# A change to a kernel

A Trainium2 kernel in raw Bass. Each change is traced through the code before it is run; then its result is given, and at the end why.

## The inputs

From the reference program:

~~~python
D_MODEL = 2048
BATCH = 1
SEQ = 256
DEPTH = 1
CHUNK = 64
HEAD_DIM = 64
A_Q_HEADS = D_MODEL // 2 // HEAD_DIM
A_KV_HEADS = A_Q_HEADS // 8
A_GROUP = A_Q_HEADS // A_KV_HEADS
A_WINDOW = 128
A_WINDOW_CHUNKS = A_WINDOW // CHUNK
B_HEADS = D_MODEL // 2 // HEAD_DIM
B_LEFT_CHUNKS = 8
B_REL_CLIP = 256
T5_BUCKETS = 32
T5_MAX_DIST = 128
D_FF = -(-8 * D_MODEL // (3 * 256)) * 256
A_QW = A_Q_HEADS * HEAD_DIM
A_KVW = A_KV_HEADS * HEAD_DIM
B_W = B_HEADS * HEAD_DIM
IN_COLS = A_QW + 2 * A_KVW + 3 * B_W + 2 * D_MODEL
EPS = 1e-6
NEG = -1e30
kernel_name = 'hybrid_swa_sink_chunk_relbias_block'
_drawn_inputs = setup_inputs
def setup_inputs(seed: int = 0) -> dict:
    key = jax.random.key(seed)
    ks = jax.random.split(key, 17)
    def nrm(k, shape, scale):
        return jax.random.normal(k, shape, jnp.float32) * scale
    return {
        'x': nrm(ks[0], (BATCH, SEQ, D_MODEL), 1.0),
        'norm_mix_g': 1.0 + nrm(ks[1], (DEPTH, D_MODEL), 0.02),
        'w_in': nrm(ks[2], (DEPTH, D_MODEL, IN_COLS), D_MODEL ** -0.5),
        'q_norm_a': 1.0 + nrm(ks[3], (DEPTH, HEAD_DIM), 0.02),
        'k_norm_a': 1.0 + nrm(ks[4], (DEPTH, HEAD_DIM), 0.02),
        'sink_a': nrm(ks[5], (DEPTH, A_Q_HEADS), 1.0),
        't5_bias': nrm(ks[6], (T5_BUCKETS, A_Q_HEADS), 0.3),
        'q_norm_b': 1.0 + nrm(ks[7], (DEPTH, HEAD_DIM), 0.02),
        'k_norm_b': 1.0 + nrm(ks[8], (DEPTH, HEAD_DIM), 0.02),
        'rel_bias_b': nrm(ks[9], (DEPTH, B_HEADS, 2 * B_REL_CLIP + 1), 0.3),
        'w_branch_a': nrm(ks[10], (DEPTH, A_QW, D_MODEL), A_QW ** -0.5),
        'w_branch_b': nrm(ks[11], (DEPTH, B_W, D_MODEL), B_W ** -0.5),
        'w_out': nrm(ks[12], (DEPTH, D_MODEL, D_MODEL), D_MODEL ** -0.5),
        'norm_ffn_g': 1.0 + nrm(ks[13], (DEPTH, D_MODEL), 0.02),
        'w_ffn_gate': nrm(ks[14], (DEPTH, D_MODEL, D_FF), D_MODEL ** -0.5),
        'w_ffn_up': nrm(ks[15], (DEPTH, D_MODEL, D_FF), D_MODEL ** -0.5),
        'w_ffn_down': nrm(ks[16], (DEPTH, D_FF, D_MODEL), D_FF ** -0.5),
    }
def setup_inputs(seed=0):
    import zlib
    import numpy as np
    out = dict(_drawn_inputs(seed))
    spreads = {}
    factors = {'norm_mix_g': 8.0,
     'q_norm_a': 8.0,
     'k_norm_a': 8.0,
     'sink_a': 8.0,
     'q_norm_b': 8.0,
     'k_norm_b': 8.0,
     'norm_ffn_g': 3.788}
    for name, (base, spread) in spreads.items():
        noise = np.random.default_rng([zlib.crc32(name.encode()), seed]).standard_normal(out[name].shape)
        drawn = base * np.exp(spread * noise) if base else spread * noise
        out[name] = __import__('jax').numpy.asarray(drawn.astype(out[name].dtype))
    for name, factor in factors.items():
        out[name] = (out[name] * factor).astype(out[name].dtype)
    return out
~~~

## The kernel

This version passes the check below. Parts that the changes do not touch are left out, as marked.

~~~python
from contextlib import ExitStack
import numpy as np
import concourse.bass as bass
from concourse import mybir
F32 = mybir.dt.float32
F32R = mybir.dt.float32r
ACT = mybir.ActivationFunctionType
ALU = mybir.AluOpType
AX = mybir.AxisListType
P = 128
COLS = 512
GROUP = COLS // P
HD = 64
PIECE_KT = 2
CHUNK_KT = 4
RAW_SLOTS = 4
SPLIT_SLOTS = 4
BIAS_SLOTS = 4
FF_BLOCKS = 4
EPS = 1e-6
NEG = -1e30
REL = 384
ORIGIN = 255
class Job:
    def __init__(self, kind, n, weight, row0, col0, cols, kts, lhs, kt0, pair):
        self.kind = kind
# ... lines 27 to 30 left out
        self.lhs, self.kt0 = lhs, kt0
# ... lines 32 to 34 left out
        self.set = None
        self.slot = 0
        self.done = 0
        self.prev = self.before = None
# ... lines 39 to 47 left out
        j.set = a.set + (b.set - a.set) * i
    if deep:
        j.prev = stepped(a.prev, b.prev, i, False)
        j.before = stepped(a.before, b.before, i, False)
    return j
def plan(d, qa, kva, qb, dff):
    kt = d // P
    kb = qa // P
    jobs, segments = [], []
    turn = [0]
    def job(kind, n, weight, row0, col0, cols, kts, lhs, kt0, pair=None):
        if pair is None:
            pair = turn[0]
            turn[0] ^= 1
        jobs.append(Job(kind, n, weight, row0, col0, cols, kts, lhs, kt0, pair))
        return jobs[-1]
    b0 = qa + 2 * kva
    ga0 = b0 + 3 * qb
    job("kv", 0, "w_in", 0, qa, 2 * kva, kt, "x", 0)
    for n in range(qa // COLS):
        job("qk", n, "w_in", 0, n * COLS, COLS, kt, "x", 0)
    for n in range(2 * qb // COLS):
        job("qk", n + qa // COLS, "w_in", 0, b0 + n * COLS, COLS, kt, "x", 0)
    for n in range(qb // COLS):
        job("v", n, "w_in", 0, b0 + 2 * qb + n * COLS, COLS, kt, "x", 0)
    for n in range(d // COLS):
        job("ga", n, "w_in", 0, ga0 + n * COLS, COLS, kt, "x", 0)
    loops = []
# ... lines 76 to 81 left out
    turn[0] = 0
# ... lines 83 to 96 left out
    last_of, piece, sets = {}, 0, 0
    for a, j in enumerate(jobs):
        j.piece0 = piece
        piece += j.pieces
        j.prev = jobs[a - 1] if a else None
        j.before = last_of.get(j.pair)
        last_of[j.pair] = j
        if j.kind in ("qk", "kv", "bb", "out", "up"):
            j.set = sets
            sets += 1
    at = 0
    for start, width, count in loops:
        segments.append(jobs[at:start])
        segments.append((jobs[start:start + width], jobs[start + width:start + 2 * width], count))
        at = start + width * count
    segments.append(jobs[at:])
    return jobs, segments
def build(nc, x, norm_mix_g, w_in, q_norm_a, k_norm_a, sink_a, t5_bias, q_norm_b, k_norm_b, rel_bias_b,
          w_branch_a, w_branch_b, w_out, norm_ffn_g, w_ffn_gate, w_ffn_up, w_ffn_down, onehot, out):
    _, S, D = x.shape
    T = S // P
    KT = D // P
    NB = D // COLS
    QA, QB = w_branch_a.shape[1], w_branch_b.shape[1]
    KVA = (w_in.shape[2] - QA - 3 * QB - 2 * D) // 2
    HA = QA // HD
    KVH = KVA // HD
    PAIRS = QA // P
    NATT = 2 * PAIRS
    NH = COLS // HD
    NG = 2 * KT + 4
    HP = P // 2
    assert T == 2 and KVA == P and QA == QB and HA == t5_bias.shape[1] and S == 4 * HD
    jobs, segments = plan(D, QA, KVA, QB, w_ffn_gate.shape[2])
# ... lines 131 to 133 left out
    LAST_DOWN = jobs[-1].done
    with ExitStack() as ctx:
        top = [nc.sbuf_base + (-nc.sbuf_base) % 64]
        def take(nbytes):
            offset = top[0]
            top[0] += nbytes + (-nbytes) % 32
            return offset
        def at(name, shape, dt, offset):
            return nc.alloc_sbuf_tensor_at(name, shape, dt, offset=offset)
        def sb(name, shape, dt=F32):
            return at(name, shape, dt, take(int(np.prod(shape[1:])) * 4))
        def sem(name):
            return ctx.enter_context(nc.semaphore(name))
# ... lines 147 to 149 left out
        xT_hi = sb("xT_hi", [P, KT, S], F32R)
        xT_lo = sb("xT_lo", [P, KT, S], F32R)
# ... lines 152 to 154 left out
        squares = at("squares", [P, T, D], F32, o_oT)
# ... lines 156 to 169 left out
        x_rows = at("x_rows", [P, T, D], F32, o_gate)
# ... lines 171 to 176 left out
        staged = at("staged", [P, T, COLS], F32, o_stage + 2 * T * COLS * 4)
        ident = sb("ident", [P, P])
        mix_rows = sb("mix_rows", [KT, P])
        g_col = sb("g_col", [P, NG])
# ... lines 181 to 184 left out
        x_ss = sb("x_ss", [P, T])
# ... lines 186 to 202 left out
        table = nc.dram_tensor("bias_table_a", [HA, REL], F32, kind="Internal").ap()
        bank = [ctx.enter_context(nc.psum_tensor(f"bank{i}", [P, COLS], F32)) for i in range(8)]
        S_BANK, T_BANK = 4, 6
# ... lines 206 to 210 left out
        x_landed = [sem(f"x_landed{i}") for i in range(NB)]
        mix_landed = sem("mix_landed")
# ... lines 213 to 222 left out
        g_ready = sem("g_ready")
# ... lines 224 to 227 left out
        x_ss_ready = sem("x_ss_ready")
        x_rs_ready = sem("x_rs_ready")
        h_ss_ready = sem("h_ss_ready")
        h_sum_ready = sem("h_sum_ready")
        h_rs_ready = sem("h_rs_ready")
        x_turned = sem("x_turned")
        scaled_ready = sem("scaled_ready")
        scaled_hi = sem("scaled_hi")
        xT_ready = sem("xT_ready")
        heads_ready = sem("heads_ready")
        q_ss_ready = sem("q_ss_ready")
        q_rs_ready = sem("q_rs_ready")
        heads_normed = sem("heads_normed")
        turned = sem("turned")
# ... lines 242 to 261 left out
        mT_ready = sem("mT_ready")
# ... lines 263 to 270 left out
        def evacuated(j):
            return {"qk": lambda: (heads_ready, j.set + 1), "kv": lambda: (heads_ready, j.set + 1),
                    "v": lambda: (v_ready, j.n + 1), "ga": lambda: (ga_ready, j.n + 1),
                    "gb": lambda: (gb_open, T * (j.n + 1)), "ba": lambda: (branch_a_gated, T * (j.n + 1)),
                    "bb": lambda: (branch_b_gated, T * (j.n + 1)), "out": lambda: (h_ready, j.n + 1),
                    "gate": lambda: (gate_ready, T * (j.n + 1)), "up": lambda: (hidden_ready, j.n + 1),
                    "down": lambda: (h_added, j.done + 1)}[j.kind]()
        def staged_for(j):
            return {"qk": lambda: (heads_normed, j.set + 1), "kv": lambda: (heads_normed, j.set + 1),
                    "bb": lambda: (merged, j.n + 1), "out": lambda: (h_ready, j.n + 1),
                    "up": lambda: (hidden_ready, j.n + 1)}[j.kind]()
        def set_read(j):
            return {"qk": lambda: (qk_ready, T * (j.set + 1)), "kv": lambda: (qk_ready, T * (j.set + 1)),
                    "bb": lambda: (mT_ready, T * (j.n + 1)), "out": lambda: (scaled_ready, NB + j.n + 1),
                    "up": lambda: (fT_ready, T * (j.n + 1))}[j.kind]()
        def columns(j):
            return bass.ds(j.n * COLS, COLS) if not isinstance(j.n, int) else slice(j.n * COLS, (j.n + 1) * COLS)
        def groups(n):
            return bass.ds(n * GROUP, GROUP) if not isinstance(n, int) else slice(n * GROUP, (n + 1) * GROUP)
        def tokens(t):
            return slice(t * P, (t + 1) * P)
        def scores_of(tile, e, t):
            return tile[:, e, 0:2 * P] if t else tile[:, e, 2 * P:3 * P]
        def att_step(j, k, ahead):
            a = j.piece0 + k - ATT_PIECE0 - ahead
            return a if a >= 0 and isinstance(j.off, int) else -1
        def run(engine, do_job):
            for segment in segments:
                if isinstance(segment, list):
                    for j in segment:
                        do_job(j)
                else:
                    first, second, count = segment
                    with engine.Fori(0, count) as i:
                        for a, b in zip(first, second):
                            do_job(stepped(a, b, i))
        block = ctx.enter_context(nc.Block())
        @block.sync
        def _(sp):
            x_view = x[0].rearrange("(t p) d -> p t d", p=P)
            out_view = out[0].rearrange("(t p) d -> p t d", p=P)
            def load_chunk(j, q):
                c = j.piece0 // 2 + q
                slot = c % RAW_SLOTS
                if c >= RAW_SLOTS:
                    sp.wait_ge(lo_ready, 2 * (c - RAW_SLOTS) + 2 + j.off)
                w = weights[j.weight]
                rows = slice(j.row0 + q * CHUNK_KT * P, j.row0 + (q + 1) * CHUNK_KT * P)
                src = w[0, rows, bass.ds(j.col0, j.cols)].rearrange("(k p) n -> p k n", p=P)
                dst = raw[:, slot, 0:CHUNK_KT * j.cols].rearrange("p (k n) -> p k n", n=j.cols)
                if c == 0:
                    sp.dma_start(dst[:, 0:PIECE_KT, :], src[:, 0:PIECE_KT, :]).then_inc(first_landed, 16)
                    dst, src = dst[:, PIECE_KT:, :], src[:, PIECE_KT:, :]
                sp.dma_start(dst, src).then_inc(landed[slot], 16)
            def load_bias(i):
                b, n = i % 2, i // 2
                slot = i % BIAS_SLOTS
                if i >= BIAS_SLOTS:
                    sp.wait_ge(scores_read, i - BIAS_SLOTS + 1)
                if b:
                    src, pitch, origin = rel_bias_b, rel_bias_b.shape[2], (rel_bias_b.shape[2] - 1) // 2 - ORIGIN
# ... lines 332 to 335 left out
                for p0, key0, keys in parts:
                    rows = bass.AP(src.tensor, src.offset + 2 * n * pitch + origin + p0 + key0,
                                   [[1, HP], [pitch, 2], [1, keys]])
                    sp.dma_start(bias[p0:p0 + HP, slot, :, key0:key0 + keys], rows).then_inc(bias_landed[slot], 16)
            def do_job(j):
                for q in range(j.pieces // 2):
                    if j.prev is None:
                        cs = slice(q * COLS, (q + 1) * COLS)
                        sp.dma_start(x_rows[:, :, cs], x_view[:, :, cs]).then_inc(x_landed[q], 16)
                    load_chunk(j, q)
                    i = att_step(j, 2 * q, 6)
                    if i >= 0 and i // 2 < NATT:
                        if i == 0:
                            sp.wait_ge(table_stored, 16)
                            sp.wait_ge(masks_ready, 1)
                        load_bias(i // 2)
                if j.kind == "bb" and j.first:
                    sp.wait_ge(o_ready, NATT)
                    sp.dma_start(h[:], x_view).then_inc(h_landed, 16)
            sp.dma_start(mix_rows[:], norm_mix_g[0].rearrange("(k p) -> k p", p=P)).then_inc(mix_landed, 16)
            run(sp, do_job)
            for n in range(NB):
                cs = slice(n * COLS, (n + 1) * COLS)
                sp.wait_ge(h_added, LAST_DOWN - NB + n + 2)
                sp.dma_start(out_view[:, :, cs], h[:, :, cs]).then_inc(out_stored, 16)
            sp.wait_ge(out_stored, 16 * NB)
        @block.gpsimd
        def _(pool):
            steps = [0]
            def in_order(ins):
                steps[0] += 1
                ins.then_inc(pool_step, 1)
                pool.wait_ge(pool_step, steps[0])
            in_order(nc.gpsimd.memset(ident[:], 0.0))
            nc.gpsimd.affine_select(out=ident[:], in_=ident[:], compare_op=ALU.not_equal, fill=1.0, base=0,
                                    pattern=[[-1, P]], channel_multiplier=1).then_inc(ident_ready, 1)
            in_order(nc.gpsimd.memset(minus_half[:], -0.5))
            pool.dma_start(g_rows[0:KT, :], norm_ffn_g[0].rearrange("(k p) -> k p", p=P)).then_inc(g_landed, 16)
            for r, g in enumerate((q_norm_a, k_norm_a, q_norm_b, k_norm_b)):
                pool.dma_start(g_rows[KT + r:KT + r + 1, :],
# ... lines 376 to 379 left out
            def rsqrt(dst, mean, sums, n, width, ready):
                in_order(nc.gpsimd.tensor_scalar(mean, sums, 1.0 / n, EPS, ALU.mult, ALU.add))
                nc.gpsimd.tensor_tensor(dst, mean, minus_half[:, 0:width], ALU.pow).then_inc(ready, 1)
# ... lines 383 to 395 left out
        def _(act):
            A = nc.scalar.activation
            def split_hi(j, k):
                p = j.piece0 + k
                c = p // 2
                if p == 0:
                    act.wait_ge(first_landed, 16)
                else:
                    act.wait_ge(landed[c % RAW_SLOTS], 16 * (c // RAW_SLOTS + 1) + 2 * j.off)
                if p >= SPLIT_SLOTS:
                    act.wait_ge(piece_used, p - SPLIT_SLOTS + 1 + j.off)
                w = PIECE_KT * j.cols
                A(w_hi[:, p % SPLIT_SLOTS, 0:w], raw[:, c % RAW_SLOTS, (p % 2) * w:(p % 2 + 1) * w],
                  ACT.Copy).then_inc(hi_ready, 1)
            def out_of_psum(j, dst, cols, func=ACT.Copy, scale=x_rs):
                for t in range(T):
                    ins = A(dst(t), bank[2 * j.pair + t][:, cols], func, scale=scale[:, t:t + 1])
                return ins
            def scaled_to_hi(n, at_group):
                act.wait_ge(scaled_ready, n + 1)
                A(xT_hi[:, groups(at_group), :].rearrange("p k (t s) -> p t k s", t=T),
                  staged[:].rearrange("p t (k s) -> p t k s", k=GROUP), ACT.Copy).then_inc(scaled_hi, 1)
            def turned_to_hi(j, dst, at_group):
                act.wait_ge(turned, j.set + 1)
                for t in range(T):
                    A(dst[:, groups(at_group), tokens(t)], bank[T_BANK + t][:].rearrange("p (k s) -> p k s", k=GROUP),
                      ACT.Copy).then_inc(rows_hi, 1)
            def turned_to_heads(j):
                act.wait_ge(turned, j.set + 1)
                if j.first:
                    act.wait_ge(g_ready, 4)
                for t in range(T):
                    if j.kind == "kv":
# ... lines 429 to 440 left out
            def follow(j, k):
                if k == 3 and j.kind in ("qk", "kv", "v", "ga", "gb", "gate"):
                    act.wait_ge(piece_used, j.piece0 + j.pieces + j.off)
                if j.kind in ("qk", "kv") and k == 3:
                    if j.set == 0:
                        act.wait_ge(x_rs_ready, 1)
                    else:
                        act.wait_ge(heads_normed, j.set)
                    if j.kind == "qk":
                        out_of_psum(j, lambda t: side_a[:, t, :], slice(0, COLS)).then_inc(heads_ready, 1)
                    else:
                        out_of_psum(j, lambda t: v_a[:, t, :], slice(KVA, 2 * KVA))
                        out_of_psum(j, lambda t: side_a[:, t, 0:KVA], slice(0, KVA)).then_inc(heads_ready, 1)
                if j.kind in ("qk", "kv") and k == 7:
                    turned_to_heads(j)
                if j.kind == "v" and k == 3:
                    act.wait_ge(table_stored, 16)
                    out_of_psum(j, lambda t: v_b[:, t, columns(j)], slice(0, COLS)).then_inc(v_ready, 1)
                if j.kind == "ga" and k == 3:
                    act.wait_ge(x_turned, NB)
                    out_of_psum(j, lambda t: gate_a[:, t, columns(j)], slice(0, COLS)).then_inc(ga_ready, 1)
                if j.kind == "gb" and k == 3:
                    act.wait_ge(ga_ready, NB)
                    if not j.first:
                        act.wait_ge(merged, j.n)
                    for t in range(T):
                        A(gate_a[:, t, columns(j)], gate_a[:, t, columns(j)], ACT.Sigmoid).then_inc(ga_open, 1)
                        A(side_a[:, t, :], bank[2 * j.pair + t][:], ACT.Sigmoid,
                          scale=x_rs[:, t:t + 1]).then_inc(gb_open, 1)
                if j.kind == "bb" and k == 5:
                    turned_to_hi(j, mT_hi, j.n)
                if j.kind == "out" and k == 4:
                    act.wait_ge(h_ready, j.n + 1)
                    if j.n:
                        act.wait_ge(h_ss_ready, T * j.n)
                    for t in range(T):
                        A(side_b[:, t, :], h[:, t, columns(j)], ACT.Square,
                          accum_out=h_ss[:, t, j.n:j.n + 1]).then_inc(h_ss_ready, 1)
                if j.kind == "out" and k == 6:
                    scaled_to_hi(NB + j.n, j.n)
                if j.kind == "gate" and k == 3:
                    if j.first:
                        act.wait_ge(h_rs_ready, 1)
                    else:
                        act.wait_ge(gate_ready, T * j.n)
                    for t in range(T):
                        A(side_a[:, t, :], bank[2 * j.pair + t][:], ACT.Sigmoid,
                          scale=h_rs[:, t:t + 1]).then_inc(gate_open, 1)
                if j.kind == "up" and k == 5:
                    turned_to_hi(j, oT_hi, j.slot)
            def exp_scores(i):
                s = i % 2
                act.wait_ge(top_ready, i + 1)
                for e in range(2):
                    for t in range(T):
                        v = scores_of(prob[:, s], e, t)
                        q = 2 * e + t
                        A(v, v, ACT.Exp, bias=minus_top[:, s, q:q + 1],
                          accum_out=row_sum[:, s, q:q + 1]).then_inc(exp_ready, 1)
                A(sink_exp[:, s, :], sink_gap[:, s, :], ACT.Exp).then_inc(exp_ready, 1)
            def copy_probT(i):
                act.wait_ge(prob_turned, i + 1)
                A(probT[:, i % 2, 0, :], bank[T_BANK][:, 0:3 * P], ACT.Copy).then_inc(probT_ready0, 1)
            def split_o(i):
                act.wait_ge(o_summed, i + 1)
                A(oT_hi[:, (i % 2) * PAIRS + i // 2, :], bank[T_BANK][:, 0:S], ACT.Copy).then_inc(o_hi, 1)
            act.wait_ge(ident_ready, 1)
            A(sink_gap[:, 0, :], ident[:, 0:4], ACT.Copy)
            def do_job(j):
                for k in range(j.pieces):
                    if j.prev is None and k % 2 == 0:
                        scaled_to_hi(k // 2, k // 2)
                    split_hi(j, k)
                    if j.prev is None and k in (5, 7):
                        for q in range(NB):
                            act.wait_ge(x_landed[q], 16)
                        t = (k - 5) // 2
                        A(squares[:, t, :], x_rows[:, t, :], ACT.Square,
                          accum_out=x_ss[:, t:t + 1]).then_inc(x_ss_ready, 1)
                    if j.prev is not None:
                        follow(j.prev, k)
                    a = att_step(j, k, SPLIT_SLOTS)
                    if a >= 0:
                        if a % 2 == 0 and a // 2 < NATT:
                            exp_scores(a // 2)
                        if 1 <= a // 2 <= NATT:
                            (split_o if a % 2 else copy_probT)(a // 2 - 1)
            run(act, do_job)
        @block.vector
        def _(dve):
            V = nc.vector
            steps = [0]
            def in_order(ins):
                steps[0] += 1
                ins.then_inc(dve_step, 1)
                dve.wait_ge(dve_step, steps[0])
            def split_lo(j, k):
                p = j.piece0 + k
                dve.wait_ge(hi_ready, p + 1 + j.off)
                w = PIECE_KT * j.cols
                V.tensor_tensor(w_lo[:, p % SPLIT_SLOTS, 0:w],
                                raw[:, p // 2 % RAW_SLOTS, (p % 2) * w:(p % 2 + 1) * w],
                                w_hi[:, p % SPLIT_SLOTS, 0:w].bitcast(F32), ALU.subtract).then_inc(lo_ready, 1)
            def scale_rows(first_bank, g0, n):
                if n:
                    dve.wait_ge(xT_ready, n)
                for t in range(T):
                    ins = V.tensor_tensor(staged[:, t, :].rearrange("p (k s) -> p k s", k=GROUP),
                                          bank[first_bank + t][:].rearrange("p (k s) -> p k s", k=GROUP),
                                          g_col[:, g0:g0 + GROUP, None].to_broadcast([P, GROUP, P]), ALU.mult)
                ins.then_inc(scaled_ready, 1)
            def scaled_to_lo(n, at_group):
                dve.wait_ge(scaled_hi, n + 1)
                turn = "p k (t s) -> p t k s"
                V.tensor_tensor(xT_lo[:, groups(at_group), :].rearrange(turn, t=T),
                                staged[:].rearrange("p t (k s) -> p t k s", k=GROUP),
                                xT_hi[:, groups(at_group), :].bitcast(F32).rearrange(turn, t=T),
                                ALU.subtract).then_inc(xT_ready, 1)
            def turned_to_lo(dst_hi, dst_lo, at_group, sets_before, ready):
                for t in range(T):
                    dve.wait_ge(rows_hi, T * sets_before + t + 1)
                    V.tensor_tensor(dst_lo[:, groups(at_group), tokens(t)],
                                    bank[T_BANK + t][:].rearrange("p (k s) -> p k s", k=GROUP),
                                    dst_hi[:, groups(at_group), tokens(t)].bitcast(F32),
                                    ALU.subtract).then_inc(ready, 1)
            def head_view(tile, nh):
                return tile[:, :, 0:nh * HD].rearrange("p t (h d) -> p t h d", d=HD)
            def add_to_h(j, ready):
                for t in range(T):
                    ins = V.tensor_tensor(h[:, t, columns(j)], bank[2 * j.pair + t][:], h[:, t, columns(j)], ALU.add)
                ins.then_inc(ready, 1)
            def follow(j, k):
                if k == 3 and j.kind in ("ba", "bb", "out", "up", "down"):
# ... lines 574 to 596 left out
                if j.kind == "ba" and k == 3:
                    if not j.first:
                        dve.wait_ge(merged, j.n)
                    for t in range(T):
                        dve.wait_ge(ga_open, T * j.n + t + 1)
                        V.tensor_tensor(side_b[:, t, :], bank[2 * j.pair + t][:], gate_a[:, t, columns(j)],
                                        ALU.mult).then_inc(branch_a_gated, 1)
                if j.kind == "bb" and k == 3:
                    for t in range(T):
                        dve.wait_ge(gb_open, T * j.n + t + 1)
                        V.tensor_tensor(side_a[:, t, :], bank[2 * j.pair + t][:], side_a[:, t, :],
                                        ALU.mult).then_inc(branch_b_gated, 1)
                    dve.wait_ge(branch_b_gated, T * (j.n + 1))
                    dve.wait_ge(turned, j.set)
                    V.tensor_tensor(staged[:], side_a[:], side_b[:], ALU.add).then_inc(merged, 1)
                if j.kind == "bb" and k == 5:
                    turned_to_lo(mT_hi, mT_lo, j.n, j.n, mT_ready)
                if j.kind == "out":
                    if k == 3:
                        dve.wait_ge(h_landed, 16)
                        add_to_h(j, h_ready)
                    if k == 5:
                        dve.wait_ge(turned, j.set + 1)
                        scale_rows(T_BANK, KT + j.n * GROUP, NB + j.n)
                        if j.n == NB - 1:
                            dve.wait_ge(h_ss_ready, T * NB)
                            V.tensor_reduce(h_sum[:], h_ss[:], AX.X, ALU.add).then_inc(h_sum_ready, 1)
                    if k == 6:
                        scaled_to_lo(NB + j.n, j.n)
                if j.kind == "gate" and k == 3:
                    for t in range(T):
                        dve.wait_ge(gate_open, T * j.n + t + 1)
                        V.scalar_tensor_tensor(side_b[:, t, :], bank[2 * j.pair + t][:], h_rs[:, t:t + 1],
                                               side_a[:, t, :], ALU.mult, ALU.mult).then_inc(gate_ready, 1)
                if j.kind == "up" and k == 3:
                    dve.wait_ge(gate_ready, T * (j.n + 1))
                    dve.wait_ge(turned, j.set)
                    for t in range(T):
                        ins = V.scalar_tensor_tensor(staged[:, t, :], bank[2 * j.pair + t][:], h_rs[:, t:t + 1],
                                                     side_b[:, t, :], ALU.mult, ALU.mult)
                    ins.then_inc(hidden_ready, 1)
                if j.kind == "up" and k == 5:
                    turned_to_lo(oT_hi, oT_lo, j.slot, NB + j.n, fT_ready)
# ... lines 640 to 667 left out
            def softmax_scale(i):
                s = i % 2
                dve.wait_ge(exp_ready, 5 * (i + 1))
                in_order(V.tensor_tensor(denom[:, s, :], row_sum[:, s, :], sink_exp[:, s, :], ALU.add))
                in_order(V.reciprocal(inv[:, s, :], denom[:, s, :]))
                for e in range(2):
                    for t in range(T):
                        v = scores_of(prob[:, s], e, t)
                        V.tensor_scalar(v, v, inv[:, s, 2 * e + t:2 * e + t + 1], None, ALU.mult)\
                            .then_inc(prob_ready, 1)
            def copy_probT(i):
                dve.wait_ge(prob_turned, i + 1)
                V.tensor_copy(probT[:, i % 2, 1, :], bank[T_BANK + 1][:, 0:3 * P]).then_inc(probT_ready1, 1)
            def split_o(i):
                dve.wait_ge(o_hi, i + 1)
                at_kt = (i % 2) * PAIRS + i // 2
                V.tensor_tensor(oT_lo[:, at_kt, :], bank[T_BANK][:, 0:S], oT_hi[:, at_kt, :].bitcast(F32),
                                ALU.subtract).then_inc(o_ready, 1)
            for slot in range(BIAS_SLOTS):
                if slot % 2 == 0:
                    V.memset(bias[0:HP, slot, :, 0:2 * HD], NEG)
                    V.memset(bias[HP:P, slot, :, 0:HD], NEG)
                ins = V.memset(bias[HP:P, slot, :, 3 * HD:], NEG)
            ins.then_inc(masks_ready, 1)
            dve.wait_ge(g_turned, 1)
            V.tensor_copy(g_col[:, 0:KT], bank[0][:, 0:KT]).then_inc(g_ready, 1)
            dve.wait_ge(g_ready, 1)
            def do_job(j):
                for k in range(j.pieces):
                    if j.prev is None and k % 2 == 0:
                        g = k // 2
                        dve.wait_ge(x_turned, g + 1)
                        scale_rows(4 + 2 * (g % 2), g * GROUP, g)
                        scaled_to_lo(g, g)
                    split_lo(j, k)
                    if j.prev is None and k == 6:
                        dve.wait_ge(table_made, 1)
                        V.tensor_copy(g_col[:, KT:NG], bank[2][:, REL:REL + NG - KT]).then_inc(g_ready, 1)
                        V.tensor_copy(table_sb[:], bank[2][0:HA, 0:REL]).then_inc(table_copied, 1)
                        dve.wait_ge(g_ready, 2)
                        for b in range(2):
                            V.tensor_scalar(gq[:, b:b + 1], g_col[:, 2 * KT + 2 * b:2 * KT + 2 * b + 1],
                                            float(HD) ** -0.5, None, ALU.mult).then_inc(g_ready, 1)
                    if j.prev is not None:
                        follow(j.prev, k)
                    a = att_step(j, k, SPLIT_SLOTS - 1)
                    if a >= 0:
                        if a % 2 == 0:
                            if a // 2 < NATT:
                                softmax_top(a // 2)
                            if 2 <= a // 2 <= NATT + 1:
                                split_o(a // 2 - 2)
                        else:
                            if 1 <= a // 2 <= NATT:
                                copy_probT(a // 2 - 1)
                            if a // 2 < NATT:
                                softmax_scale(a // 2)
# ... lines 725 to 728 left out
        @block.tensor
        def _(pe):
            M = nc.tensor.matmul
            turn = nc.tensor.transpose
            def turn_x(g):
                pe.wait_ge(x_landed[g], 16)
                if g >= 2:
                    pe.wait_ge(scaled_ready, g - 1)
                for t in range(T):
                    for c in range(GROUP):
                        ins = turn(bank[4 + 2 * (g % 2) + t][:, c * P:(c + 1) * P],
                                   x_rows[:, t, g * COLS + c * P:g * COLS + (c + 1) * P], ident[:])
                ins.then_inc(x_turned, 1)
            def turn_set(j):
                pe.wait_ge(*staged_for(j))
                src = h[:, :, columns(j)] if j.kind == "out" else staged
                for t in range(T):
                    for g in range(KVH if j.kind == "kv" else GROUP):
                        ins = turn(bank[T_BANK + t][:, g * P:(g + 1) * P], src[:, t, g * P:(g + 1) * P], ident[:])
                ins.then_inc(turned, 1)
            def scores(i):
                b, n = i % 2, i // 2
                if i == 0:
                    pe.wait_ge(qk_ready, T * (3 * PAIRS // GROUP + 1))
                else:
                    pe.wait_ge(scores_read, i)
                for t in (1, 0):
                    for e in range(2):
                        rows = slice(e * HD, (e + 1) * HD)
                        keys = slice(0, (t + 1) * P)
                        k = qT[rows, 2 * PAIRS + n, keys] if b else kT_a[rows, 2 * n // (HA // KVH), keys]
                        dst = bank[S_BANK + e][:, 0:2 * P] if t else bank[S_BANK + e][:, 2 * P:3 * P]
                        ins = M(dst, qT[rows, b * PAIRS + n, tokens(t)], k, start=True, stop=True)
                ins.then_inc(scores_ready, 1)
            def turn_probs(i):
                pe.wait_ge(prob_ready, 4 * (i + 1))
                if i:
                    pe.wait_ge(o_ready, i)
                for e in range(2):
                    for c in range(3):
                        cs = slice(c * P, (c + 1) * P)
                        ins = turn(bank[T_BANK + e][:, cs], prob[:, i % 2, e, cs], ident[:])
                ins.then_inc(prob_turned, 1)
            def values(i):
                b, n = i % 2, i // 2
                pe.wait_ge(probT_ready0, i + 1)
                pe.wait_ge(probT_ready1, i + 1)
                if i == 0:
                    pe.wait_ge(v_ready, QB // COLS)
                for e in range(2):
                    rows = slice(e * HD, (e + 1) * HD)
# ... lines 780 to 782 left out
                    M(bank[T_BANK][rows, 0:P], keys0, part[2], start=True, stop=True)
                    M(bank[T_BANK][rows, P:2 * P], keys0, part[0], start=True, stop=False)
                    ins = M(bank[T_BANK][rows, P:2 * P], keys1, part[1], start=False, stop=True)
                ins.then_inc(o_summed, 1)
            def operand_ready(j, kt):
                g = kt // GROUP
                if j.prev is None:
                    pe.wait_ge(xT_ready, g + 1)
                if j.kind == "ba" and j.first and g == 0:
                    pe.wait_ge(o_ready, NATT)
                if j.kind == "out" and j.first:
                    pe.wait_ge(mT_ready, T * (g + 1))
                if j.kind == "gate" and j.first:
                    pe.wait_ge(xT_ready, NB + g + 1)
                if j.kind == "down" and j.first:
                    pe.wait_ge(fT_ready, T * (j.row0 // COLS + g + 1))
            def multiply(j, k):
                p = j.piece0 + k
                hi, lo = lhs[j.lhs]
                pe.wait_ge(lo_ready, p + 1 + j.off)
                for q in range(PIECE_KT):
                    kt = k * PIECE_KT + q
                    if kt % GROUP == 0:
                        operand_ready(j, kt)
                    w = slice(q * j.cols, (q + 1) * j.cols)
                    for t in range(T):
                        sums = bank[2 * j.pair + t][:, 0:j.cols]
                        x_hi, x_lo = hi[:, j.kt0 + kt, tokens(t)], lo[:, j.kt0 + kt, tokens(t)]
                        M(sums, x_hi, w_hi[:, p % SPLIT_SLOTS, w], start=kt == 0, stop=False)
                        M(sums, x_lo, w_hi[:, p % SPLIT_SLOTS, w], start=False, stop=False)
                        ins = M(sums, x_hi, w_lo[:, p % SPLIT_SLOTS, w], start=False, stop=kt == j.kts - 1)
                ins.then_inc(piece_used, 1)
            pe.wait_ge(ident_ready, 1)
            turn_x(0)
            pe.wait_ge(mix_landed, 16)
            turn(bank[0][:, 0:KT], mix_rows[:], ident[0:KT, 0:KT]).then_inc(g_turned, 1)
            turn_x(1)
            pe.wait_ge(g_ready, 1)
            def do_job(j):
                if j.before is not None:
                    pe.wait_ge(*evacuated(j.before))
                elif j.pair == 1:
                    pe.wait_ge(table_copied, 1)
                for k in range(j.pieces):
                    a = att_step(j, k, 0)
                    if a >= 0 and a % 2 == 0 and a // 2 < NATT:
                        scores(a // 2)
                    multiply(j, k)
                    if j.prev is None and k in (0, 2):
                        turn_x(k // 2 + 2)
                    if j.prev is None and k == 5:
                        pe.wait_ge(g_landed, 16 * 5)
                        pe.wait_ge(t5_landed, 32)
                        turn(bank[2][:, REL:REL + NG - KT], g_rows[:], ident[0:NG - KT, 0:NG - KT])
                        M(bank[2][0:HA, 0:REL], t5[:], t5_hot[:], start=True, stop=True).then_inc(table_made, 1)
                    if j.prev is not None and j.prev.set is not None:
                        if k == (4 if j.prev.kind in ("qk", "kv") else 1):
                            turn_set(j.prev)
                        if k == j.pieces - 1:
                            pe.wait_ge(*set_read(j.prev))
                    if a >= 0 and 1 <= a // 2 <= NATT:
                        (values if a % 2 else turn_probs)(a // 2 - 1)
            run(pe, do_job)
_INS = ["x", "norm_mix_g", "w_in", "q_norm_a", "k_norm_a", "sink_a", "t5_bias", "q_norm_b", "k_norm_b", "rel_bias_b",
        "w_branch_a", "w_branch_b", "w_out", "norm_ffn_g", "w_ffn_gate", "w_ffn_up", "w_ffn_down"]
def t5_one_hot(buckets=32, max_dist=128):
    rel = np.arange(REL) - ORIGIN
    nb = buckets // 2
    exact = nb // 2
    n = np.abs(rel)
    large = exact + (np.log(np.maximum(n, 1) / exact) / np.log(max_dist / exact) * (nb - exact)).astype(np.int32)
    bucket = (rel > 0) * nb + np.where(n < exact, n, np.minimum(large, nb - 1))
    return (np.arange(buckets)[:, None] == bucket[None, :]).astype(np.float32)
def kernel(**inputs):
# ... lines 857 to 860 left out
    for name in _INS + ["onehot"]:
        a = t5_one_hot() if name == "onehot" else np.ascontiguousarray(inputs[name])
        arrays[f"in_{name}"] = a
        args.append(nc.dram_tensor(f"in_{name}", a.shape, mybir.dt.from_np(a.dtype), kind="ExternalInput").ap())
    out = nc.dram_tensor("out", inputs["x"].shape, F32, kind="ExternalOutput").ap()
# ... lines 866 to 869 left out
~~~

## The check

Each version is built for the chip and then run in the instruction-level simulator with its race detector on. The run must end, and the outputs must be finite and agree with the reference within bounds. A version can fail by a data race, a semaphore race, a deadlock, NaN or inf, wrong values, a read of memory that it has not written, or a refusal by the build. The simulator fills memory that was never written with NaN and refuses most reads of bytes that still belong to an earlier tile.

## Change 1, to the kernel above

~~~diff
--- before.py
+++ after.py
@@ -63,9 +63,10 @@
         return jobs[-1]
     b0 = qa + 2 * kva
     ga0 = b0 + 3 * qb
-    job("kv", 0, "w_in", 0, qa, 2 * kva, kt, "x", 0)
     for n in range(qa // COLS):
         job("qk", n, "w_in", 0, n * COLS, COLS, kt, "x", 0)
+        if n == 0:
+            job("kv", 0, "w_in", 0, qa, 2 * kva, kt, "x", 0)
     for n in range(2 * qb // COLS):
         job("qk", n + qa // COLS, "w_in", 0, b0 + n * COLS, COLS, kt, "x", 0)
     for n in range(qb // COLS):
@@ -231,8 +232,7 @@
         h_sum_ready = sem("h_sum_ready")
         h_rs_ready = sem("h_rs_ready")
         x_turned = sem("x_turned")
-        scaled_ready = sem("scaled_ready")
-        scaled_hi = sem("scaled_hi")
+        gained_hi = sem("gained_hi")
         xT_ready = sem("xT_ready")
         heads_ready = sem("heads_ready")
         q_ss_ready = sem("q_ss_ready")
@@ -281,7 +281,7 @@
                     "up": lambda: (hidden_ready, j.n + 1)}[j.kind]()
         def set_read(j):
             return {"qk": lambda: (qk_ready, T * (j.set + 1)), "kv": lambda: (qk_ready, T * (j.set + 1)),
-                    "bb": lambda: (mT_ready, T * (j.n + 1)), "out": lambda: (scaled_ready, NB + j.n + 1),
+                    "bb": lambda: (mT_ready, T * (j.n + 1)), "out": lambda: (xT_ready, KT // 2 + 2 * (j.n + 1)),
                     "up": lambda: (fT_ready, T * (j.n + 1))}[j.kind]()
         def columns(j):
             return bass.ds(j.n * COLS, COLS) if not isinstance(j.n, int) else slice(j.n * COLS, (j.n + 1) * COLS)
@@ -339,9 +339,6 @@
                     sp.dma_start(bias[p0:p0 + HP, slot, :, key0:key0 + keys], rows).then_inc(bias_landed[slot], 16)
             def do_job(j):
                 for q in range(j.pieces // 2):
-                    if j.prev is None:
-                        cs = slice(q * COLS, (q + 1) * COLS)
-                        sp.dma_start(x_rows[:, :, cs], x_view[:, :, cs]).then_inc(x_landed[q], 16)
                     load_chunk(j, q)
                     i = att_step(j, 2 * q, 6)
                     if i >= 0 and i // 2 < NATT:
@@ -352,7 +349,6 @@
                 if j.kind == "bb" and j.first:
                     sp.wait_ge(o_ready, NATT)
                     sp.dma_start(h[:], x_view).then_inc(h_landed, 16)
-            sp.dma_start(mix_rows[:], norm_mix_g[0].rearrange("(k p) -> k p", p=P)).then_inc(mix_landed, 16)
             run(sp, do_job)
             for n in range(NB):
                 cs = slice(n * COLS, (n + 1) * COLS)
@@ -411,10 +407,14 @@
                 for t in range(T):
                     ins = A(dst(t), bank[2 * j.pair + t][:, cols], func, scale=scale[:, t:t + 1])
                 return ins
-            def scaled_to_hi(n, at_group):
-                act.wait_ge(scaled_ready, n + 1)
-                A(xT_hi[:, groups(at_group), :].rearrange("p k (t s) -> p t k s", t=T),
-                  staged[:].rearrange("p t (k s) -> p t k s", k=GROUP), ACT.Copy).then_inc(scaled_hi, 1)
+            def gained_to_hi(first_bank, kt0, g0, pair0):
+                for i in range(GROUP // 2):
+                    act.wait_ge(x_turned, pair0 + i + 1)
+                    for c in range(2):
+                        kt = 2 * i + c
+                        ins = A(xT_hi[:, kt0 + kt, :], bank[first_bank + i][:, c * S:(c + 1) * S], ACT.Copy,
+                                scale=g_col[:, g0 + kt:g0 + kt + 1])
+                    ins.then_inc(gained_hi, 1)
             def turned_to_hi(j, dst, at_group):
                 act.wait_ge(turned, j.set + 1)
                 for t in range(T):
@@ -457,7 +457,7 @@
                     act.wait_ge(table_stored, 16)
                     out_of_psum(j, lambda t: v_b[:, t, columns(j)], slice(0, COLS)).then_inc(v_ready, 1)
                 if j.kind == "ga" and k == 3:
-                    act.wait_ge(x_turned, NB)
+                    act.wait_ge(x_turned, KT // 2)
                     out_of_psum(j, lambda t: gate_a[:, t, columns(j)], slice(0, COLS)).then_inc(ga_ready, 1)
                 if j.kind == "gb" and k == 3:
                     act.wait_ge(ga_ready, NB)
@@ -476,8 +476,8 @@
                     for t in range(T):
                         A(side_b[:, t, :], h[:, t, columns(j)], ACT.Square,
                           accum_out=h_ss[:, t, j.n:j.n + 1]).then_inc(h_ss_ready, 1)
-                if j.kind == "out" and k == 6:
-                    scaled_to_hi(NB + j.n, j.n)
+                if j.kind == "out" and k == 5:
+                    gained_to_hi(T_BANK, j.n * GROUP, KT + j.n * GROUP, KT // 2 + 2 * j.n)
                 if j.kind == "gate" and k == 3:
                     if j.first:
                         act.wait_ge(h_rs_ready, 1)
@@ -504,19 +504,26 @@
             def split_o(i):
                 act.wait_ge(o_summed, i + 1)
                 A(oT_hi[:, (i % 2) * PAIRS + i // 2, :], bank[T_BANK][:, 0:S], ACT.Copy).then_inc(o_hi, 1)
+            x_view = x[0].rearrange("(t p) d -> p t d", p=P)
+            act.dma_start(mix_rows[:], norm_mix_g[0].rearrange("(k p) -> k p", p=P)).then_inc(mix_landed, 16)
+            for q in range(NB):
+                cs = slice(q * COLS, (q + 1) * COLS)
+                act.dma_start(x_rows[:, :, cs], x_view[:, :, cs]).then_inc(x_landed[q], 16)
             act.wait_ge(ident_ready, 1)
             A(sink_gap[:, 0, :], ident[:, 0:4], ACT.Copy)
             def do_job(j):
                 for k in range(j.pieces):
+                    split_hi(j, k)
                     if j.prev is None and k % 2 == 0:
-                        scaled_to_hi(k // 2, k // 2)
-                    split_hi(j, k)
-                    if j.prev is None and k in (5, 7):
+                        if k == 0:
+                            act.wait_ge(g_ready, 1)
+                        g = k // 2
+                        gained_to_hi(4 + 2 * (g % 2), g * GROUP, g * GROUP, 2 * g)
+                    if j.prev is jobs[0] and k < T:
                         for q in range(NB):
                             act.wait_ge(x_landed[q], 16)
-                        t = (k - 5) // 2
-                        A(squares[:, t, :], x_rows[:, t, :], ACT.Square,
-                          accum_out=x_ss[:, t:t + 1]).then_inc(x_ss_ready, 1)
+                        A(squares[:, k, :], x_rows[:, k, :], ACT.Square,
+                          accum_out=x_ss[:, k:k + 1]).then_inc(x_ss_ready, 1)
                     if j.prev is not None:
                         follow(j.prev, k)
                     a = att_step(j, k, SPLIT_SLOTS)
@@ -541,21 +548,15 @@
                 V.tensor_tensor(w_lo[:, p % SPLIT_SLOTS, 0:w],
                                 raw[:, p // 2 % RAW_SLOTS, (p % 2) * w:(p % 2 + 1) * w],
                                 w_hi[:, p % SPLIT_SLOTS, 0:w].bitcast(F32), ALU.subtract).then_inc(lo_ready, 1)
-            def scale_rows(first_bank, g0, n):
-                if n:
-                    dve.wait_ge(xT_ready, n)
-                for t in range(T):
-                    ins = V.tensor_tensor(staged[:, t, :].rearrange("p (k s) -> p k s", k=GROUP),
-                                          bank[first_bank + t][:].rearrange("p (k s) -> p k s", k=GROUP),
-                                          g_col[:, g0:g0 + GROUP, None].to_broadcast([P, GROUP, P]), ALU.mult)
-                ins.then_inc(scaled_ready, 1)
-            def scaled_to_lo(n, at_group):
-                dve.wait_ge(scaled_hi, n + 1)
-                turn = "p k (t s) -> p t k s"
-                V.tensor_tensor(xT_lo[:, groups(at_group), :].rearrange(turn, t=T),
-                                staged[:].rearrange("p t (k s) -> p t k s", k=GROUP),
-                                xT_hi[:, groups(at_group), :].bitcast(F32).rearrange(turn, t=T),
-                                ALU.subtract).then_inc(xT_ready, 1)
+            def gained_to_lo(first_bank, kt0, g0, pair0):
+                for i in range(GROUP // 2):
+                    dve.wait_ge(gained_hi, pair0 + i + 1)
+                    for c in range(2):
+                        kt = 2 * i + c
+                        ins = V.scalar_tensor_tensor(xT_lo[:, kt0 + kt, :], bank[first_bank + i][:, c * S:(c + 1) * S],
+                                                     g_col[:, g0 + kt:g0 + kt + 1],
+                                                     xT_hi[:, kt0 + kt, :].bitcast(F32), ALU.mult, ALU.subtract)
+                    ins.then_inc(xT_ready, 1)
             def turned_to_lo(dst_hi, dst_lo, at_group, sets_before, ready):
                 for t in range(T):
                     dve.wait_ge(rows_hi, T * sets_before + t + 1)
@@ -616,13 +617,10 @@
                         dve.wait_ge(h_landed, 16)
                         add_to_h(j, h_ready)
                     if k == 5:
-                        dve.wait_ge(turned, j.set + 1)
-                        scale_rows(T_BANK, KT + j.n * GROUP, NB + j.n)
+                        gained_to_lo(T_BANK, j.n * GROUP, KT + j.n * GROUP, KT // 2 + 2 * j.n)
                         if j.n == NB - 1:
                             dve.wait_ge(h_ss_ready, T * NB)
                             V.tensor_reduce(h_sum[:], h_ss[:], AX.X, ALU.add).then_inc(h_sum_ready, 1)
-                    if k == 6:
-                        scaled_to_lo(NB + j.n, j.n)
                 if j.kind == "gate" and k == 3:
                     for t in range(T):
                         dve.wait_ge(gate_open, T * j.n + t + 1)
@@ -694,12 +692,10 @@
             dve.wait_ge(g_ready, 1)
             def do_job(j):
                 for k in range(j.pieces):
+                    split_lo(j, k)
                     if j.prev is None and k % 2 == 0:
                         g = k // 2
-                        dve.wait_ge(x_turned, g + 1)
-                        scale_rows(4 + 2 * (g % 2), g * GROUP, g)
-                        scaled_to_lo(g, g)
-                    split_lo(j, k)
+                        gained_to_lo(4 + 2 * (g % 2), g * GROUP, g * GROUP, 2 * g)
                     if j.prev is None and k == 6:
                         dve.wait_ge(table_made, 1)
                         V.tensor_copy(g_col[:, KT:NG], bank[2][:, REL:REL + NG - KT]).then_inc(g_ready, 1)
@@ -732,16 +728,27 @@
             turn = nc.tensor.transpose
             def turn_x(g):
                 pe.wait_ge(x_landed[g], 16)
-                if g >= 2:
-                    pe.wait_ge(scaled_ready, g - 1)
-                for t in range(T):
-                    for c in range(GROUP):
-                        ins = turn(bank[4 + 2 * (g % 2) + t][:, c * P:(c + 1) * P],
-                                   x_rows[:, t, g * COLS + c * P:g * COLS + (c + 1) * P], ident[:])
-                ins.then_inc(x_turned, 1)
+                for i in range(GROUP // 2):
+                    if g >= 2:
+                        pe.wait_ge(xT_ready, 2 * (g - 2) + i + 1)
+                    for c in range(2):
+                        for t in range(T):
+                            col = g * COLS + (2 * i + c) * P
+                            ins = turn(bank[4 + 2 * (g % 2) + i][:, c * S + t * P:c * S + (t + 1) * P],
+                                       x_rows[:, t, col:col + P], ident[:])
+                    ins.then_inc(x_turned, 1)
             def turn_set(j):
                 pe.wait_ge(*staged_for(j))
-                src = h[:, :, columns(j)] if j.kind == "out" else staged
+                if j.kind == "out":
+                    for i in range(GROUP // 2):
+                        for c in range(2):
+                            for t in range(T):
+                                col = j.n * COLS + (2 * i + c) * P
+                                ins = turn(bank[T_BANK + i][:, c * S + t * P:c * S + (t + 1) * P],
+                                           h[:, t, col:col + P], ident[:])
+                        ins.then_inc(x_turned, 1)
+                    return
+                src = staged
                 for t in range(T):
                     for g in range(KVH if j.kind == "kv" else GROUP):
                         ins = turn(bank[T_BANK + t][:, g * P:(g + 1) * P], src[:, t, g * P:(g + 1) * P], ident[:])
@@ -786,20 +793,20 @@
                 ins.then_inc(o_summed, 1)
             def operand_ready(j, kt):
                 g = kt // GROUP
-                if j.prev is None:
-                    pe.wait_ge(xT_ready, g + 1)
                 if j.kind == "ba" and j.first and g == 0:
                     pe.wait_ge(o_ready, NATT)
                 if j.kind == "out" and j.first:
                     pe.wait_ge(mT_ready, T * (g + 1))
                 if j.kind == "gate" and j.first:
-                    pe.wait_ge(xT_ready, NB + g + 1)
+                    pe.wait_ge(xT_ready, KT // 2 + 2 * (g + 1))
                 if j.kind == "down" and j.first:
                     pe.wait_ge(fT_ready, T * (j.row0 // COLS + g + 1))
             def multiply(j, k):
                 p = j.piece0 + k
                 hi, lo = lhs[j.lhs]
                 pe.wait_ge(lo_ready, p + 1 + j.off)
+                if j.prev is None:
+                    pe.wait_ge(xT_ready, k + 1)
                 for q in range(PIECE_KT):
                     kt = k * PIECE_KT + q
                     if kt % GROUP == 0:
@@ -813,9 +820,9 @@
                         ins = M(sums, x_hi, w_lo[:, p % SPLIT_SLOTS, w], start=False, stop=kt == j.kts - 1)
                 ins.then_inc(piece_used, 1)
             pe.wait_ge(ident_ready, 1)
-            turn_x(0)
             pe.wait_ge(mix_landed, 16)
             turn(bank[0][:, 0:KT], mix_rows[:], ident[0:KT, 0:KT]).then_inc(g_turned, 1)
+            turn_x(0)
             turn_x(1)
             pe.wait_ge(g_ready, 1)
             def do_job(j):
@@ -828,8 +835,8 @@
                     if a >= 0 and a % 2 == 0 and a // 2 < NATT:
                         scores(a // 2)
                     multiply(j, k)
-                    if j.prev is None and k in (0, 2):
-                        turn_x(k // 2 + 2)
+                    if j.prev is None and k in (1, 3):
+                        turn_x((k - 1) // 2 + 2)
                     if j.prev is None and k == 5:
                         pe.wait_ge(g_landed, 16 * 5)
                         pe.wait_ge(t5_landed, 32)
~~~

### Trace

1. The diff, hunk by hunk.
 - `plan`: the kv job moves from first to second, after qk n=0.
 - Semaphores: `scaled_ready` and `scaled_hi` go; `gained_hi` comes.
 - `set_read` for "out": now `(xT_ready, KT // 2 + 2 * (j.n + 1))`.
 - Sync: the x and `mix_rows` loads leave; ACT issues them instead.
 - ACT: `gained_to_hi` replaces `scaled_to_hi` (banks 4..7 to `xT_hi`, scale `g_col`); the "ga" wait becomes `x_turned` 8; "out" moves to k 5; `split_hi` precedes the gain; squares run in job 1 at k 0 and 1.
 - DVE: `gained_to_lo` replaces `scale_rows` and `scaled_to_lo`; `staged` is no longer used for x or out; the "out" wait on `turned` goes.
 - PE: `turn_x` works in pairs of kt per bank; `turn_set` has its own "out" branch with an early return; `xT_ready` waits move to `multiply`; `turn_x` comes at k 1 and 3; the gain transpose comes before `turn_x(0)`.

2. Job order. D=2048, KT=16, NB=4, eight pieces per job. Sets are given in list order by `if j.kind in ("qk", "kv", "bb", "out", "up")`: qk0=0, kv=1, qk1=2, four more qk = 3..6. Pairs alternate, so job 0 uses banks 0 and 1, and job 1 uses banks 2 and 3 behind `pe.wait_ge(table_copied, 1)`. Bank 0 holds the turned gains until `pe.wait_ge(g_ready, 1)`. Whether the unseen head-norm code on Pool and DVE, and `turned_to_heads`, depend on kv being set 0 is left out; nothing is guessed there.

3. Does the start-up hang? PE does the gain transpose, then `turn_x(0)` and `turn_x(1)`, giving `x_turned` 4. ACT at k=0 does `split_hi(0)`, waits `g_ready` 1, then pairs 0 and 1. DVE at k=0 does `split_lo(0)`, then pairs 0 and 1, so `xT_ready` is 2. PE `multiply(0)` and `multiply(1)` need `xT_ready` 1 and 2. Then `turn_x(2)` needs `xT_ready` 1 and 2, which are met. At k=2 group 1 gives `xT_ready` 4; `multiply(3)` needs 4, then `turn_x(3)` needs 3 and 4. ACT at k=4 needs `piece_used` 1 and `x_turned` 5 and 6; at k=6 it needs `piece_used` 3 and `x_turned` 8. PE has reached `turn_x(3)` by then without needing later ACT work. The start-up runs through.

4. Do banks 4..7 collide? In `turn_x`, pair i of group g writes bank `4 + 2 * (g % 2) + i`. ACT reads that bank after `x_turned`, DVE after `gained_hi`, and PE rewrites it after `xT_ready, 2 * (g - 2) + i + 1`. Three engines take turns on each bank, as the Trainium skill's PSUM page demands; the increment sits on the engine instructions themselves. No collision is found.

5. Are the new operands legal? `A(..., ACT.Copy, scale=g_col[:, ...])` takes a `[P, 1]` scale, which the ScalarE page allows. `scalar_tensor_tensor` has one PSUM tensor, one SBUF tensor and a `[P, 1]` scalar, all starting at partition 0: one PSUM tensor input only, so it is legal. The result is `x*g - hi`, the same low part as before. Column `c * S + t * P` holds token block t of kt, matching `xT_hi[:, kt, :]`.

6. Who writes the `g_col` columns first? Columns 0..15 are copied by DVE before `g_ready` 1, which ACT awaits. Columns KT onward come at DVE k=6 of job 0; ACT reads them only in "out", after a `g_ready` 4 wait in `turned_to_heads`. Closed.

7. Squares: `if j.prev is jobs[0] and k < T` is met in job 1 at k=0 and 1, before `follow` at k=3 waits `x_rs_ready`. The x DMAs were issued by ACT before its first wait. `gate_a` later overlays `x_rows`, and the "ga" wait for `x_turned` 8 equals the four groups of two. Both counts agree.

8. "out" counts. Each out job makes two `x_turned`: 8 + 2n + 1 and + 2, matching `pair0 = KT // 2 + 2 * j.n`. `gained_hi` follows, and `xT_ready` reaches 8 + 2(n+1), matching `set_read`. The gate's wait at g=3 is 16. These agree. The new branch begins with `pe.wait_ge(*staged_for(j))`, that is `h_ready`, so h is complete when it is turned.

9. What does the early return skip? The only printed increment of `turned` is the last line of `turn_set`, `ins.then_inc(turned, 1)`. The "out" branch ends in `return` after `then_inc(x_turned, 1)`, so an out job no longer raises `turned`. Who counts `turned` by set number? Among the printed lines, `turned_to_heads` and `turned_to_hi`: `act.wait_ge(turned, j.set + 1)`; "bb": `dve.wait_ge(turned, j.set)`; "up": `dve.wait_ge(turned, j.set)`. Is "out" still numbered as a set? The plan's tuple of kinds is outside every hunk and still contains "out". The hunk offsets show no hidden edit there.

10. Counting. qk and kv take sets 0..6 and raise `turned` to 7. The four bb jobs take sets 7..10; bb n waits for 7+n and makes 8+n, so `turned` ends at 11. The four out jobs take sets 11..14 and leave `turned` at 11. The first up job is set 15. At k=3 of its follow-up DVE executes `dve.wait_ge(turned, 15)`; the value is 11.

11. Can something raise it later? PE's next `turn_set` is for that up job, and it first waits `(hidden_ready, 1)`. `hidden_ready` is incremented after the DVE instructions standing behind the wait for 15. DVE waits for PE and PE waits for DVE. ACT would also wait for 16 at k=5. Even without that cycle, one up job could lift `turned` only to 12. Whether up jobs run inside a `Fori` or not, `stepped` computes `j.set` from the same numbers. The passing code lifted `turned` to 15 through the four out jobs, so its count agreed.

12. Could a failure come earlier? The phases before the FFN show ordered hand-overs in steps 3 to 8. The remaining risk is the unseen per-set code with kv at set 1. If that code goes by job kind it is unaffected; the printed lines do not settle it.

13. Weighing. The certain fault on every schedule is the missing `turned` increments: the kernel should reach the first up job and then stall, with `turned` at 11 against a wait for 15. No data race or uninitialised read was established before it. The forecast is a deadlock.

Verdict before the run: it deadlocks (chance of passing: 3 in 100).

### Result

The version deadlocked.

~~~text
DeadlockException: Deadlock detected!
simulate(): machine quiescent with 23 timeline(s) still parked — deadlock:
  core 0 I-3497: parked on SemWait { wait: SyncWait { sync_type: semaphore, id: 143, ant_name: Some("turned"), wait_mode: sem_ge_reg, wait_value: None, wait_reg: Some("DVE_tmp_3494") }, receive_overhead_ns: 7 }
  core 0 I-434: parked on SemWait { wait: SyncWait { sync_type: semaphore, id: 106, ant_name: Some("lo_ready"), wait_mode: sem_ge_reg, wait_value: None, wait_reg: Some("SP_tmp_431") }, receive_overhead_ns: 0 }
  core 0 I-7178: parked on SemWait { wait: SyncWait { sync_type: semaphore, id: 169, ant_name: Some("hidden_ready"), wait_mode: sem_ge_reg, wait_value: None, wait_reg: Some("PE_tmp_7140") }, receive_overhead_ns: 29 }
[cut]
~~~

## Trying a fix

Step 9 found this fault and step 10 its count. The message's I-3497 is DVE parked on `turned`, and I-7178 is PE parked on `hidden_ready`: the two halves of step 11's cycle. I-434, SP on `lo_ready`, stands behind them. The rest is cut. Each out job must raise `turned` once.

~~~diff
--- before.py
+++ after.py
@@ -747,4 +747,6 @@
                                 ins = turn(bank[T_BANK + i][:, c * S + t * P:c * S + (t + 1) * P],
                                            h[:, t, col:col + P], ident[:])
+                                if i == GROUP // 2 - 1 and c == 1 and t == 0:
+                                    ins.then_inc(turned, 1)
                         ins.then_inc(x_turned, 1)
                     return
~~~

Four out jobs lift `turned` from 11 to 15, so the first up job passes and its own transposes make 16. The increment sits on the last transpose but one, because the last already raises `x_turned`; no reader of the out banks goes by `turned`, and `staged` was last read by the bb transposes. The counts for `xT_ready` stay as they were. The risk is a second fault in the FFN phase, which the deadlock kept from running. Chance of passing: 88 in 100.

The patched version passed the check.

The run confirms that raising `turned` once per out job cures the stall; it did not run on a chip. Nothing of the change is given up, but for out jobs `turned` now rises one transpose before the set is complete. "Each out job must raise `turned` once" is too strong: the up waits in DVE's `follow` and in `turned_to_hi` could ask for `NB` less instead.

## Why change 1 failed

The deciding rule comes from the code: a wait on `turned` for `j.set` or `j.set + 1` is met only if the increments that can come before it reach that number. Here each set number below the threshold has to bring one. Before the change, all kinds went through the last line of `turn_set`, so numbering and count agreed. A chip would hang too (not run): no increment exists to meet the wait, and the Trainium skill's "Debugging Trainium Hangs" page lists unsatisfiable semaphore waits among hang causes.

The trace in hindsight. The forecast was right. Steps 9 to 11 decided it, and their figures hold on a recount. The message prints registers instead of values, so that the stall is at the first up job is likely, not read from it.

Step 2's "eight pieces per job" is false for the ba and bb jobs: `w_branch_a` and `w_branch_b` have 1024 rows, which `load_chunk` reads in chunks of 512 rows and two pieces each, so a ba or bb job has four; the forecast does not rest on it. Step 6's claim that ACT reads the later `g_col` columns "only in "out"" is false: the left-out lines of `turned_to_heads` read some of them too, after its `g_ready` 4 wait. Steps 2 and 12 left open the unseen per-set code with kv at set 1; the patched version passes with that order kept, which settles it for this check.

To carry over. When a branch that returns early skips an increment, recount every wait that derives its threshold from a running job or set number, including the numbering code that the change leaves untouched.
